# A change to a kernel

A Trainium2 kernel in Tile for eight cores. Each change is traced through the code before it is run; then its result is given, and at the end why.

## The inputs

From the reference program:

~~~python
D_MODEL = 1024
BATCH = 1
SEQ = 1024
DEPTH = 1
SSM_EXPAND = 2
SSM_D_INNER = SSM_EXPAND * D_MODEL
SSM_HEAD_DIM = 64
SSM_HEADS = SSM_D_INNER // SSM_HEAD_DIM
SSM_GROUPS = 8
SSM_STATE = 128
SSM_CONV = 4
SSM_CHUNK = 256
SSM_XBC = SSM_D_INNER + 2 * SSM_GROUPS * SSM_STATE
SC_WIDTH = D_MODEL
SC_CONV = 3
D_IN_PROJ = SSM_D_INNER + SSM_XBC + SSM_HEADS + 4 * SC_WIDTH
SPLIT_Z = SSM_D_INNER
SPLIT_XBC = SPLIT_Z + SSM_XBC
SPLIT_DT = SPLIT_XBC + SSM_HEADS
SPLIT_SCB = SPLIT_DT + SC_WIDTH
SPLIT_SCC = SPLIT_SCB + SC_WIDTH
SPLIT_SCX = SPLIT_SCC + SC_WIDTH
N_BRANCH = 2
DN_ALPHA = (2 * DEPTH) ** 0.25
DN_BETA = (8 * DEPTH) ** -0.25
LN_EPS = 1e-5
RMS_EPS = 1e-5
DT_MIN = 1e-3
DT_MAX = 1e-1
kernel_name = "hybrid_ssd_shortconv_gated_merge"
_drawn_inputs = setup_float32
def setup_float32(seed: int = 0) -> dict:
    key = jax.random.key(0)
    ks = jax.random.split(key, 20)
    f32 = jnp.float32
    nrm = lambda k, shape, sc: jax.random.normal(k, shape, f32) * sc
    u_dt = jax.random.uniform(ks[7], (DEPTH, SSM_HEADS), f32)
    dt0 = jnp.exp(u_dt * (math.log(DT_MAX) - math.log(DT_MIN)) + math.log(DT_MIN))
    dt_bias = dt0 + jnp.log(-jnp.expm1(-dt0))
    return {
        "x": nrm(ks[0], (BATCH, SEQ, D_MODEL), 1.0),
        "c": nrm(ks[1], (BATCH, D_MODEL), 1.0),
        "w_mod": nrm(ks[2], (DEPTH, D_MODEL, 3 * D_MODEL), 0.5 * D_MODEL ** -0.5),
        "b_mod": nrm(ks[3], (DEPTH, 3 * D_MODEL), 0.01),
        "w_in": nrm(ks[4], (DEPTH, D_MODEL, D_IN_PROJ), D_MODEL ** -0.5),
        "conv_ssm_w": nrm(ks[5], (DEPTH, SSM_CONV, SSM_XBC), SSM_CONV ** -0.5),
        "conv_ssm_b": nrm(ks[6], (DEPTH, SSM_XBC), 0.01),
        "dt_bias": dt_bias,
        "a_log": jnp.log(jax.random.uniform(ks[8], (DEPTH, SSM_HEADS), f32, 1.0, 16.0)),
        "d_skip": 1.0 + nrm(ks[9], (DEPTH, SSM_HEADS), 0.1),
        "ssm_norm_w": 1.0 + nrm(ks[10], (DEPTH, SSM_D_INNER), 0.1),
        "conv_sc_w": nrm(ks[11], (DEPTH, SC_CONV, SC_WIDTH), SC_CONV ** -0.5),
        "w_branch_a": nrm(ks[12], (DEPTH, SSM_D_INNER, D_MODEL), DN_BETA * SSM_D_INNER ** -0.5),
        "w_branch_b": nrm(ks[13], (DEPTH, SC_WIDTH, D_MODEL), DN_BETA * SC_WIDTH ** -0.5),
        "w_gate": nrm(ks[14], (DEPTH, D_MODEL, N_BRANCH * D_MODEL), D_MODEL ** -0.5),
        "b_gate": nrm(ks[15], (DEPTH, N_BRANCH * D_MODEL), 0.01),
        "w_out": nrm(ks[16], (DEPTH, D_MODEL, D_MODEL), DN_BETA * D_MODEL ** -0.5),
        "ln_g": 1.0 + nrm(ks[17], (DEPTH, D_MODEL), 0.1),
        "ln_b": nrm(ks[18], (DEPTH, D_MODEL), 0.01),
    }
def setup_float32(seed=0):
    import zlib
    import numpy as np
    out = dict(_drawn_inputs(seed))
    spreads = {}
    factors = {'b_mod': 8.0,
     'conv_ssm_b': 8.0,
     'd_skip': 8.0,
     'ssm_norm_w': 6.386,
     'b_gate': 30.065,
     'ln_b': 5.848}
    for name, (base, spread) in spreads.items():
        noise = np.random.default_rng([zlib.crc32(name.encode()), seed]).standard_normal(out[name].shape)
        drawn = base * np.exp(spread * noise) if base else spread * noise
        out[name] = __import__('jax').numpy.asarray(drawn.astype(out[name].dtype))
    for name, factor in factors.items():
        out[name] = (out[name] * factor).astype(out[name].dtype)
    return out
def setup_inputs():
    return {k: jnp.asarray(v).astype(jnp.bfloat16) for k, v in setup_float32(0).items()}
~~~

## The kernel

This version passes the check below. Parts that the changes do not touch are left out, as marked.

~~~python
import contextlib
import heapq
from concourse import mybir
import concourse.bass as bass
from concourse.libnrt import logical_to_physical_core_id, PhysicalAddress, get_fabric
A = mybir.AluOpType
AF = mybir.ActivationFunctionType
BF = mybir.dt.bfloat16
F32 = mybir.dt.float32
I32 = mybir.dt.int32
AX = mybir.AxisListType
SP = mybir.EngineType.SP
# ... lines 13 to 15 left out
def input_shard_spec():
    return {
        "c": (None, ALLC),
        "w_mod": (None, ALLC, None),
        "dt_bias": (None, ALLC),
        "a_log": (None, ALLC),
        "d_skip": (None, ALLC),
# ... lines 23 to 31 left out
    def __init__(self, tag, make):
        self.tag, self.make, self.tile, self.users = tag, make, None, []
    def __getitem__(self, i):
        if self.tile is None:
            self.tile = self.make()
        return self.tile[i]
class Plan:
# ... lines 39 to 45 stand in the diff
                deps.add(self.writer[k])
        for k in w:
            if k in self.writer:
                deps.add(self.writer[k])
            deps.update(self.readers.get(k, ()))
        n = len(self.ops)
        bufs = [k for k in (*r, *w) if isinstance(k, Buf)]
        for b in set(bufs):
            b.users.append(n)
        for k in r:
            self.readers.setdefault(k, []).append(n)
        for k in w:
            self.writer[k] = n
# ... lines 59 to 64 stand in the diff
        n = len(ops)
        succ = [[] for _ in range(n)]
        left = [len(o[3]) for o in ops]
        ready_at = [o[5] for o in ops]
        for i, o in enumerate(ops):
            for d in o[3]:
                succ[d].append(i)
# ... lines 72 to 77 stand in the diff
            if not left[i]:
                heapq.heappush(events, (ready_at[i], 0, i))
        while events:
            t = events[0][0]
            while events and events[0][0] <= t + 1e-9:
                _, kind, i = heapq.heappop(events)
                eng = ops[i][0]
                if kind == 0:
                    queue.setdefault(eng, []).append((ops[i][4], i))
                elif kind == 1:
                    busy[eng] = None
                    for b in ops[i][6]:
# ... lines 90 to 92 left out
                    for j in succ[i]:
                        left[j] -= 1
                        lag = (0.0 if eng == "T" else 0.1) if ops[j][0] == eng else 0.2
                        ready_at[j] = max(ready_at[j], t + lag)
                        if not left[j]:
                            heapq.heappush(events, (max(t, ready_at[j]), 0, j))
            for eng in sorted(queue):
                if busy.get(eng) is not None:
                    continue
                for item in sorted(queue[eng]):
                    i = item[1]
                    need = {}
                    for b in ops[i][6]:
                        if b not in held:
                            need[b.tag] = need.get(b.tag, 0) + 1
                    if any(free[g] < c for g, c in need.items()):
                        continue
                    for b in ops[i][6]:
                        if b not in held:
                            held.add(b)
                            free[b.tag] -= 1
                    queue[eng].remove(item)
# ... lines 115 to 121 stand in the diff
        for i in order:
            if ops[i][2] is not None:
                ops[i][2]()
        return order
def kernel(tc, ins, outs):
    nc = tc.nc
    groups = [list(range(8))]
    V, S, P, T, SY = nc.vector, nc.scalar, nc.gpsimd, nc.tensor, nc.sync
    def after(a, b, sync=True):
        kind = mybir.DependencyClass.Sync if sync else mybir.DependencyClass.NoSync
        tc.add_manual_dep(a.ins, b.ins.name, mybir.DependencyInfo(kind, mybir.DependencyReason.DATA))
    with tc.sbuf_pool(name="keep", bufs=1) as kp, \
            tc.sbuf_pool(name="work", bufs=2) as wp, \
            tc.psum_pool(name="ps", bufs=1) as pp, \
            tc.manual_schedule():
        def keep(name, shape, dt=BF):
            return kp.tile(shape, dt, name=name)
        def work(name, shape, dt=BF, bufs=2):
            return wp.tile(shape, dt, name=name, tag=name, bufs=bufs)
        def ps(tag, shape, dt=F32):
            return pp.tile(shape, dt, name="p_" + tag, tag=tag, bufs={"mm": 3, "tr": 2, "cs": 2, "y": 1}[tag])
# ... lines 143 to 145 left out
        uT = [ub[:, h] for h in range(2)]
        yrecv = [keep(f"yrecv{h}", [128, 8, 192]) for h in range(2)]
        wa_lo = keep("wa_lo", [128, 8, 1024])
        wa_hi = ub[:].rearrange("p h r f -> p (h r f)").rearrange("p (k n) -> p k n", k=8)
        wo = keep("wo", [128, 8, 1024])
        win = keep("win", [128, 10272])
        fin = [win[:, a:a + 8 * w].rearrange("p (r f) -> p r f", r=8)
# ... lines 153 to 159 stand in the diff
            gather_all = dict(repeat="R p f -> S p R f")
            wmod = wo[:, 0:3, :].rearrange("p a b -> p (a b)")
            xo = keep("xo", [128, 1024])
            ccol = keep("ccol", [128, 1])
# ... lines 164 to 181 stand in the diff
            slow = keep("slow", [128, 128])
            ones = keep("ones", [128, 128])
            P.memset(ones[:], 1.0)
            def select(dst, src, op, step=1):
                P.affine_select(out=dst, in_=src, pattern=[[step, 128]], compare_op=op, fill=0.0,
                                base=0, channel_multiplier=-step)
# ... lines 188 to 208 stand in the diff
            def load_wg(q, width=256):
                return SY.dma_start(out=wg[:, :, width * q:width * q + width],
# ... lines 211 to 243 stand in the diff
            warm_up(12)
            usend = keep("usend", [128, 2, 8, 64])
            for k in range(8):
                src = pts[k % 2][:, k // 2, :].rearrange("p (h t) -> p h t", h=2)
                if k % 2 == 0:
                    last_u = V.tensor_scalar(usend[:, :, k, :], src, ss_[:, 8 + k:9 + k], ss_[:, k:k + 1],
                                             op0=A.mult, op1=A.add)
# ... lines 251 to 262 stand in the diff
            for t in range(2):
                SY.dma_start(out=rows[4 * t:4 * t + 4, :], in_=cw[:, bass.ds(pid * 256 + 128 * t, 128)])
            SY.dma_start(out=rows[8:12, :], in_=cw[:, bass.ds(pid * 128 + 2048, 128)])
            SY.dma_start(out=rows[12:16, :], in_=cw[:, bass.ds(pid * 128 + 3072, 128)])
            SY.dma_start(out=rows[16:18, :], in_=cbi[bass.ds(pid * 256, 256)].rearrange("(k f) -> k f", f=128))
            SY.dma_start(out=rows[18:19, :], in_=cbi[bass.ds(pid * 128 + 2048, 128)].unsqueeze(0))
            SY.dma_start(out=rows[19:20, :], in_=cbi[bass.ds(pid * 128 + 3072, 128)].unsqueeze(0))
            SY.dma_start(out=rows[20:23, :], in_=ins["conv_sc_w"][0])
            SY.dma_start(out=rows[23:25, :], in_=ins["ssm_norm_w"][0].rearrange("(k f) -> k f", f=128))
            w_C, _ = load_win(3072, 5120, 128)
            w_sc = [load_win(4096 + 1024 * q, 6176 + 1024 * q, 128)[0] for q in range(4)]
            SY.dma_start(out=wmod[:, 2048:3072], in_=ins["w_mod"][0, :, 2048:3072])
# ... lines 275 to 281 stand in the diff
            for q in range(4):
                SY.dma_start(out=wb[:, 2 * q:2 * q + 2, :], in_=wbd[:, 2 * q:2 * q + 2, :])
            wad = ins["w_branch_a"][0].rearrange("(k p) n -> p k n", p=128)
            for q in range(4):
                SY.dma_start(out=wa_lo[:, 2 * q:2 * q + 2, :], in_=wad[:, 2 * q:2 * q + 2, :])
            lng = keep("lng", [128, 768])
            lnb = keep("lnb", [128, 768])
            for w, off in ((512, 0), (256, 512)):
                n = 1024 // w
                for c in range(n):
                    rs = slice(128 // n * c, 128 // n * (c + 1))
                    for t, nm in ((lng, "ln_g"), (lnb, "ln_b")):
                        SY.dma_start(out=t[rs, off:off + w],
                                     in_=ins[nm][0:1, w * c:w * c + w].broadcast_to([128 // n, w]))
            select(triu[:], ones[:], A.is_ge)
            select(slow[:], ones[:], A.is_gt, -1)
# ... lines 298 to 300 left out
            P.memset(cx[:, 0:2], 0.0)
            pairs = {}
            for w in (512, 256):
                m = pairs[w] = keep(f"pair{w}", [128, 128], F32)
                P.memset(m[:], 0.0)
                step = 128 * w // 1024
                for base in range(step - 128, 128, step):
                    P.affine_select(out=m[:], in_=m[:], pattern=[[1, 128]], compare_op=A.not_equal,
                                    fill=w / 1024, base=base, channel_multiplier=-1)
            epsm = keep("epsm", [128, 128], F32)
            P.memset(epsm[:], 1e-5 / ALPHA ** 2 / 128)
            eps3 = keep("eps3", [128, 3], F32)
            P.memset(eps3[:], 0.0)
            P.memset(eps3[:, 1:2], 1.0)
            th = keep("gth", [128, 16, 128])
            hvf = keep("hvf", [128, 12], F32)
            ea = keep("ea", [128, 4], F32)
            dsk = keep("dsk", [128, 4])
            zg = keep("zg", [128, 8, 256])
            dtv = keep("dtv", [128, 8, 4], F32)
# ... lines 321 to 326 left out
            L = keep("L", [128, 8, 4, 128])
            edt = keep("edt", [128, 3, 8, 4], F32)
            tob = keep("tob", [128, 8, 4])
            wx = [w_xs[:, :, 0:128], w_xs[:, :, 128:256], w_B, w_C]
# ... lines 331 to 335 left out
            gbc = xn
            ots = [keep("ot0", [128, 512])] + [keep(f"ot1{q}", [128, 256]) for q in range(2)]
            caps = {"mm": 3, "tr": 2, "cs": 2, "y": 1}
            sbuf_caps = {"b512": 7, "rh": 4, "xb": 2, "cbm": 2, "M": 2, "xdt": 2, "xw": 2, "state": 3,
                         "sd": 1, "y0": 2, "y1": 2, "sq": 1, "yn": 2, "dg": 2, "mb": 1, "ma": 2, "mx": 1, "tiny": 8}
            plan = Plan({**caps, **sbuf_caps})
            op = plan.op
            def pbuf(tag, shape, dt=F32):
                return Buf(tag, lambda: ps(tag, shape, dt))
            def sbuf(tag, shape, dt=BF):
# ... lines 346 to 355 stand in the diff
            def gate_tile(m):
                q = m // 2
                if m % 2 == 0:
                    gate_ps[q] = pbuf("mm", [128, 2, 128])
                p = gate_ps[q]
                def mms():
                    for k in range(8):
                        T.matmul(p[:, m % 2, :], wg[:, k, 128 * m:128 * m + 128], usend[:, :, k, :],
                                 start=k == 0, stop=k == 7)
                op("T", 0.55, mms, r=[f"wg{m // 2}"], w=[p])
                if m % 2 == 1:
                    op("V", 0.33, lambda: V.tensor_tensor(
# ... lines 368 to 388 stand in the diff
                        skip[:, t, :].rearrange("p (a b) -> p a b", a=2), ident[:].rearrange("p (a b) -> p a b", a=2),
                        dsk[:, 2 * t:2 * t + 2].unsqueeze(2).broadcast_to([128, 2, 64]), op=A.mult),
                       r=["dsk"], w=["skip"])
                p = pbuf("cs", [128, 25], BF)
                op("T", 0.12, lambda: T.transpose(p[:, :], rows[:], ident[0:25, 0:25]), r=["rows"], w=[p])
# ... lines 394 to 412 stand in the diff
                    rh = sbuf("rh", [128, 4, 128])
# ... lines 414 to 436 stand in the diff
                acc = b512()
                op("S", 0.66, lambda: S.activation(acc[:, :], p[:, :], AF.Identity, scale=cxw[t][3], bias=cxb[t]),
                   r=[p, "col"], w=[acc])
                if h:
                    op("S", 0.48, lambda: S.activation(raw[t][:, 3:515], p[:, :], AF.Copy), r=[p], w=[("raw", t)])
                    for k in (2, 1, 0):
                        op("V", 0.66, lambda k=k: V.scalar_tensor_tensor(
                            acc[:, :], raw[t][:, k:k + 512], cxw[t][k], acc[:, :], op0=A.mult, op1=A.add),
                           r=[("raw", t)], w=[acc])
                else:
                    for k in (2, 1, 0):
                        n = 3 - k
                        op("V", 0.66, lambda k=k, n=n: V.scalar_tensor_tensor(
                            acc[:, n:512], p[:, 0:512 - n], cxw[t][k], acc[:, n:512], op0=A.mult, op1=A.add),
# ... lines 451 to 460 stand in the diff
                c = b512()
                op("S", 0.48, lambda: S.activation(c[:, :], pc[:, :], AF.Copy), r=[pc], w=[c])
                px = proj(w_sc[2], "w_sc", h)
                op("V", 0.6, lambda: V.tensor_tensor(cx[:, 2 + o:2 + o + 512], px[:, :], c[:, :], op=A.mult),
                   r=[px, c], w=[("cx", h)])
                acc = b512()
                cxs = [("cx", g) for g in range(h + 1)]
                op("S", 0.7, lambda: S.activation(acc[:, :], cx[:, o:o + 512], AF.Copy, scale=scw[:, 0:1]),
                   r=[*cxs, "col"], w=[acc])
                for k in range(1, 3):
                    op("V", 0.66, lambda k=k: V.scalar_tensor_tensor(
                        acc[:, :], cx[:, o + k:o + k + 512], scw[:, k:k + 1], acc[:, :], op0=A.mult, op1=A.add),
# ... lines 473 to 479 stand in the diff
                    ysend[h][:, :, 2, :], pb[:, :].rearrange("p (s t) -> p s t", t=64),
                    acc[:, :].rearrange("p (s t) -> p s t", t=64), op=A.mult), r=[pb, acc], w=[("ysend", h, "v")])
            states = {}
            def hb(ap, n=64):
                return ap.unsqueeze(2).broadcast_to([128, 4, n])
            def chunk(j):
                cs, hh = slice(128 * j, 128 * j + 128), j // 4
                ptr = pbuf("tr", [128, 3, 128], BF)
                def transposes():
                    for q, t in enumerate((0, 1, 2)):
                        T.transpose(ptr[:, q, :], act[t][:, cs], ident[:])
                op("T", 0.21, transposes, r=[("act", t, hh) for t in range(3)], w=[ptr])
# ... lines 492 to 494 left out
                op("S", 0.37, lambda: S.activation(xb[:, :, :], ptr[:, :, :], AF.Copy), r=[ptr], w=[xb])
                op("V", 0.33, lambda: V.tensor_tensor(xdt[:, :, :], x4(), hb(dth[:, j, :]), op=A.mult),
                   r=[xb, "dth"], w=[xdt])
                op("P", 0.57, lambda: P.tensor_tensor(xw[:, :, :], xdt[:, :, :], hb(tob[:, j, :]), op=A.mult),
                   r=[xdt, "tob"], w=[xw])
                pcs, cbm, M = pbuf("cs", [128, 128]), sbuf("cbm", [128, 128]), sbuf("M", [128, 4, 128])
                op("T", 0.07, lambda: T.matmul(pcs[:, :], act[2][:, cs], act[3][:, cs], start=True, stop=True),
                   r=[("act", 2, hh), ("act", 3, hh)], w=[pcs])
                op("V", 0.2, lambda: V.tensor_tensor(cbm[:, :], pcs[:, :], triu[:], op=A.mult), r=[pcs], w=[cbm])
                op("V", 0.335, lambda: V.tensor_tensor(
                    M[:, :, :], L[:, j], cbm[:, :].unsqueeze(1).broadcast_to([128, 4, 128]), op=A.mult),
                   r=[cbm, ("L", j)], w=[M])
                if j < 7:
                    psn, st = pbuf("cs", [128, 4, 64]), sbuf("state", [128, 4, 64])
                    states[j] = st
                    op("T", 0.13, lambda: T.matmul(psn[:, :, :], xb[:, 2, :], xw[:, :, :], start=True, stop=True),
                       r=[xb, xw], w=[psn])
                    if j > 0:
                        sd, old = sbuf("sd", [128, 4, 64], F32), states[j - 1]
                        op("P", 0.57, lambda: P.tensor_tensor(sd[:, :, :], old[:, :, :], hb(edt[:, 1, j, :]),
                                                              op=A.mult), r=[old, "edt"], w=[sd])
                        op("V", 0.33, lambda: V.tensor_tensor(st[:, :, :], psn[:, :, :], sd[:, :, :], op=A.add),
                           r=[psn, sd], w=[st])
                    else:
                        op("V", 0.25, lambda: V.tensor_copy(st[:, :, :], psn[:, :, :]), r=[psn], w=[st])
# ... lines 520 to 533 left out
                    op("V", 0.33, lambda: V.tensor_tensor(y0[:, :, :], py[:, 1], hb(edt[:, 0, j, :]), op=A.mult),
                       r=[py, "edt"], w=[y0])
                    op("V", 0.33, lambda: V.tensor_tensor(y1[:, :, :], py[:, 0], y0[:, :, :], op=A.add),
                       r=[py, y0], w=[y1])
                else:
                    op("V", 0.33, lambda: V.tensor_copy(y1[:, :, :], py[:, 0]), r=[py], w=[y1])
                yb, sq = ybufs[hh][:, j % 4, :], sbuf("sq", [128, 256])
                op("P", 0.57, lambda: P.tensor_tensor(yb, y1[:, :, :].rearrange("p a b -> p (a b)"), zg[:, j, :],
                                                     op=A.mult), r=[y1, ("zg", j)], w=[("yb", j)])
                op("S", 0.3, lambda: S.activation(sq[:, :], yb, AF.Square, accum_out=sums[hh][:, j % 4:j % 4 + 1]),
                   r=[("yb", j)], w=[sq, ("ss", j)])
            def half_out(h):
                ve, r = sbuf("tiny", [128, 8], F32), sbuf("tiny", [128, 8], F32)
                op("V", 0.1, lambda: V.tensor_scalar(ve[:, 0:4], sums[h][:], 1.0 / 256, 1e-5, op0=A.mult, op1=A.add),
                   r=[("ss", j) for j in range(4 * h, 4 * h + 4)], w=[ve])
                op("P", 1.0, lambda: P.tensor_tensor(r[:, 0:4], ve[:, 0:4], mhalf[:], op=A.pow), r=[ve], w=[r])
# ... lines 550 to 552 left out
                    op("V", 0.2, lambda jj=jj, yn=yn: V.tensor_scalar(
                        yn[:, :], ybufs[h][:, jj, :], r[:, jj:jj + 1], None, op0=A.mult),
                       r=[r, ("yb", 4 * h + jj)], w=[yn])
# ... lines 556 to 559 left out
                for c in range(2):
                    op("S", 0.6, lambda c=c: S.activation(
                        ysend[h][:, :, c, :], pt[:, c, :].rearrange("p (s t) -> p s t", t=64),
                        AF.Copy, scale=nrm[:, c:c + 1]), r=[pt, "col"], w=[("ysend", h, c)])
                op("P", 0.1, lambda: broadcast(3 + h, yrecv[h][:], ysend[h][:].rearrange("p s c t -> p s (c t)"),
                                               rearrange="R P S F -> S P R F"),
                   r=[("ysend", h, q) for q in (0, 1, "v")], w=["sent", ("sent", h)])
                op("X", 4.0, None, r=[("sent", h)], w=[("yrecv", h)])
            def residual_gate():
                p = pbuf("cs", [128, 8])
                def mms():
                    for j in range(8):
                        T.matmul(p[:, j:j + 1], wmod[:, 2048 + 128 * j:2176 + 128 * j], ccol[:], start=True, stop=True)
                op("X", 0.0, None, w=["wmod2"], nb=21.0)
                op("T", 0.2, mms, r=["wmod2"], w=[p])
                op("V", 0.1, lambda: V.tensor_copy(modv[:, 16:24], p[:, :]), r=[p], w=["modv"])
                op("P", 0.1, lambda: broadcast(5, gatall[:], modv[:, 16:24], **gather_all), r=["modv"], w=["sent"])
                op("X", 12.0, None, r=["sent"], w=["gatall"])
                op("X", 0.0, None, w=[("wo", k) for k in range(4, 8)], nb=26.0)
                def load():
                    for q in range(2):
                        SY.dma_start(out=wo[:, 2 * q:2 * q + 2, :], in_=wod[:, 2 * q:2 * q + 2, :])
                op("SP", 3.3, load, r=["modv"], w=["wo_issue"], nb=36.0)
                op("X", 8.0, None, r=["wo_issue"], w=[("wo", k) for k in range(4)])
            def gate_row():
                op("V", 0.15, lambda: V.tensor_reduce(gat[:], gatall[:].rearrange("p r f -> p f r"), axis=AX.X,
                                                      op=A.add), r=["gatall"], w=["gat"])
                op("V", 0.1, lambda: V.tensor_tensor(gat[:], gat[:], col2[:, 16:24], op=A.add), w=["gat"])
                for c in range(2):
                    pgb = pbuf("mm", [128, 4, 128])
                    for k in range(4):
                        dg = sbuf("dg", [128, 128])
                        op("V", 0.16, lambda c=c, k=k, dg=dg: V.tensor_scalar(
                            dg[:, :], ident[:], gat[:, 4 * c + k:4 * c + k + 1], None, op0=A.mult),
                           r=["gat"], w=[dg])
                        op("T", 0.1, lambda k=k, dg=dg, pgb=pgb: T.matmul(pgb[:, k, :], ones[:], dg[:, :],
                                                                         start=True, stop=True), r=[dg], w=[pgb])
                    op("S", 0.48, lambda c=c, pgb=pgb: S.activation(
# ... lines 598 to 608 stand in the diff
                ts = slice(64 * h, 64 * h + 64)
# ... lines 610 to 621 stand in the diff
                   r=[pb] + [("th", q) for q in range(4, 8)], w=[mb])
# ... lines 623 to 635 stand in the diff
                    op("V", 0.17, lambda ma=ma, gs=gs: V.tensor_tensor(mx[:, gs, :], ma[:, :, :], mb[:, gs, :],
                                                                       op=A.add), r=[ma, mb, mx], w=[(mx, g)])
                if h == 0:
                    finish(0, mx, pa, ts, 64, 0, 0)
                else:
                    finish(1, mx, pa, slice(64, 96), 32, 0, 512)
                    finish(2, mx, pa, slice(96, 128), 32, 32, 512)
            def finish(i, mx, pa, ts, nt, t0, off):
                n = 128 // nt
                w = 1024 // n
                po = pbuf(("y", "mm", "tr")[i], [128, w])
                def residual():
                    for c in range(n):
                        T.matmul(po[nt * c:nt * c + nt, :], ident[:, ts], xo[:, w * c:w * c + w],
                                 start=True, stop=False, tile_position=(0, nt * c))
                def out_mm(k0):
                    for k in range(k0, k0 + 4):
                        for c in range(n):
                            T.matmul(po[nt * c:nt * c + nt, :], mx[:, k, t0:t0 + nt], wo[:, k, w * c:w * c + w],
                                     start=False, stop=k == 7, tile_position=(0, nt * c))
                op("T", 0.3, residual, r=[pa], w=[po])
                for k0 in (0, 4):
                    op("T", 1.05 * w / 512, lambda k0=k0: out_mm(k0),
                       r=[mx, (mx, k0 // 4)] + [("wo", k) for k in range(k0, k0 + 4)], w=[po])
                d = w / 512
                s6, s3, ms, var, r, t = (sbuf("tiny", [128, 8], F32) for _ in range(6))
                t = b512()
                pst = pbuf("cs", [128, 3])
                op("T", 0.1, lambda: T.matmul(pst[:, :], epsm[:], eps3[:], start=True, stop=False), r=[pa], w=[pst])
                op("V", 0.6 * d, lambda: V.bn_stats(s6[:, 0:6], po[:, :]), r=[po], w=[s6])
                op("V", 0.1, lambda: V.bn_aggr(s3[:, 0:2], s6[:, 0:6]), r=[s6], w=[s3])
                op("V", 0.07, lambda: V.tensor_scalar(s3[:, 2:3], s3[:, 0:1], -1.0, None, op0=A.mult), w=[s3])
                op("V", 0.07, lambda: V.scalar_tensor_tensor(s3[:, 1:2], s3[:, 0:1], s3[:, 0:1], s3[:, 1:2],
                                                             op0=A.mult, op1=A.add), w=[s3])
                op("T", 0.2, lambda: T.matmul(pst[:, :], pairs[w][:], s3[:, 0:3], start=False, stop=True),
                   r=[s3], w=[pst])
                op("V", 0.1, lambda: V.tensor_copy(ms[:, 0:3], pst[:, :]), r=[pst], w=[ms])
                op("V", 0.1, lambda: V.scalar_tensor_tensor(var[:, 0:1], ms[:, 0:1], ms[:, 2:3], ms[:, 1:2],
                                                            op0=A.mult, op1=A.add), r=[ms], w=[var])
                op("P", 0.5, lambda: P.tensor_tensor(r[:, 0:1], var[:, 0:1], mhalf[:, 0:1], op=A.pow),
                   r=[var], w=[r])
                ot = ots[i]
                op("V", 0.66 * d, lambda: V.scalar_tensor_tensor(
                    t[:, 0:w], po[:, :], ms[:, 0:1], lng[:, off:off + w], op0=A.subtract, op1=A.mult),
                   r=[po, ms], w=[t], late=1)
                op("V", 0.66 * d, lambda: V.scalar_tensor_tensor(
                    ot[:], t[:, 0:w], r[:, 0:1], lnb[:, off:off + w], op0=A.mult, op1=A.add),
                   r=[t, r], w=[("ot", i)], late=1)
                op("P", 0.5, lambda: store(i), r=[("ot", i), "sent"], w=["gather"])
            gather = []
            def store(i):
                if not gather:
                    stack.close()
                    gather.append(stack.enter_context(
                        tc.collective(replica_groups=groups, shared_outs=fin, sems=3, stream="gather")))
                cg, ot, fi = gather[0], ots[i], fin[i]
                recv = cg.sems[i]
                for arm in tc.SwitchCoreId([POOL]):
# ... lines 694 to 697 left out
                    cg.remote_dma(fi[:, r, :], ot[:], remote_sem=recv, pid=root.pnc, routing_id=root.rid,
                                  dma_engine_mask=route_mask(arm.pa, root))
# ... lines 700 to 705 left out
                else:
                    od = outs[0][0].rearrange("(h r q t) (c f) -> h q c t r f", h=2, r=8, q=2, c=4)[1, i - 1]
                n = 2 if i == 0 else 4
                for c in range(n):
                    (SY, S)[c % 2].dma_start(out=od[c], in_=fi[128 // n * c:128 // n * (c + 1), :, :])
            def load_wa_hi():
# ... lines 712 to 734 stand in the diff
            residual_gate()
            plan.prio = 4
            for t in (2, 3, 0, 1):
                conv_x(t, 1)
            silu_z(1)
# ... lines 740 to 746 stand in the diff
            plan.prio = 2
            half_out(0)
            plan.prio = 6
            shortconv(1)
            plan.prio = 2
# ... lines 752 to 758 stand in the diff
            plan.prio = 9
            merge(0)
            plan.prio = 10
            merge(1)
            plan.run()
~~~

## The check

Each version is built for the chip and then run in the instruction-level simulator with its race detector on. The run must end, and the outputs must be finite and agree with the reference within bounds. A version can fail by a data race, a semaphore race, a deadlock, NaN or inf, wrong values, a read of memory that it has not written, or a refusal by the build. The simulator fills memory that was never written with NaN and refuses most reads of bytes that still belong to an earlier tile. Tile gives a tile its slot at its first write; tiles of one tag take their slots in the order in which the code first writes them, while other ready work may be reordered; a deadlock over slots is found when the kernel is built. The race detector takes semaphore waits and drains, with what follows from them, as order. Queue order serves between TensorE's matmuls and transposes, except in the row-tile case below; on another engine it does not order a compute instruction's write after an earlier compute instruction's read, whatever the distance. It also counts as data races, when nothing orders them, two engines on one PSUM bank and 32-partition quadrant, reads included; two matmuls from different row tiles of one tiling mode into one bank and quadrant; and two Pool instructions in which different Q7 cores both read or both write the same 16 partitions, the cores being counted from each operand's start partition. A wait on an engine's compute instruction covers its earlier compute instructions. Most reads of SBUF or PSUM bytes last written under another tensor's name are refused, padding included.

## Change 1, to the kernel above

~~~diff
--- before.py
+++ after.py
@@ -39,7 +39,8 @@
     def __init__(self, slots):
         self.ops, self.writer, self.readers, self.slots = [], {}, {}, slots
         self.prio = 0
-    def op(self, eng, dur, fn, r=(), w=(), nb=0.0, late=0):
+        self.tables = {}
+    def op(self, eng, dur, fn, r=(), w=(), nb=0.0, late=0, tab=None):
         deps = set()
         for k in r:
             if k in self.writer:
@@ -59,6 +60,8 @@
             self.readers[k] = []
         deps.discard(n)
         self.ops.append((eng, dur, fn, deps, (self.prio + late, n), nb, set(bufs)))
+        if tab:
+            self.tables[n] = tab
         return n
     def run(self):
         ops = self.ops
@@ -72,6 +75,7 @@
         free = dict(self.slots)
         held, remaining = set(), {}
         queue, busy, events, order = {}, {}, [], []
+        table, idle_from = "E", 0.0
         for i, o in enumerate(ops):
             for b in o[6]:
                 remaining[b] = len(b.users)
@@ -115,7 +119,13 @@
                     order.append(i)
                     if eng != "X":
                         busy[eng] = i
-                    heapq.heappush(events, (t + ops[i][1], 1, i))
+                    dur = ops[i][1]
+                    if eng == "S":
+                        if table not in self.tables.get(i, table):
+                            table = self.tables[i][0]
+                            dur += max(0.0, 1.28 - (t - idle_from))
+                        idle_from = t + dur
+                    heapq.heappush(events, (t + dur, 1, i))
                     if eng != "X":
                         break
         assert len(order) == n, "the plan cannot run"
@@ -153,7 +163,7 @@
                for a, w in ((0, 512), (4096, 256), (6144, 256))]
         shared = [modall[:], gatall[:]] + uT + [t[:] for t in yrecv]
         with contextlib.ExitStack() as stack:
-            cc = stack.enter_context(tc.collective(replica_groups=groups, shared_outs=shared, sems=6))
+            cc = stack.enter_context(tc.collective(replica_groups=groups, shared_outs=shared, sems=7))
             def broadcast(slot, out, src, **kw):
                 inc = cc.remote_dma_broadcast_einops(out, src, remote_sem=cc.sems[slot], **kw)
                 cc.wait_inc(cc.sems[slot], inc, acquire=[out])
@@ -164,18 +174,15 @@
             S.dma_start(out=wmod[:, 0:1024], in_=ins["w_mod"][0, :, 0:1024])
             S.dma_start(out=ccol[:], in_=ins["c"].rearrange("o p -> p o"))
             S.dma_start(out=wmod[:, 1024:2048], in_=ins["w_mod"][0, :, 1024:2048])
-            rows2 = keep("rows2", [40, 128])
-            S.dma_start(out=rows2[0:24, :], in_=ins["b_mod"][0].rearrange("(k f) -> k f", f=128))
-            S.dma_start(out=rows2[24:40, :], in_=ins["b_gate"][0].rearrange("(k f) -> k f", f=128))
             pid = SY.partition_id()
-            for h in range(2):
-                SY.dma_start(out=xo[64 * h:64 * h + 64, :], in_=ins["x"][0, bass.ds(pid * 64 + 512 * h, 64), :])
+            SY.dma_start(out=xo[:].rearrange("(h t) d -> h t d", h=2),
+                         in_=ins["x"][0].rearrange("(h q) d -> h q d", h=2)[:, bass.ds(pid * 64, 64), :])
             win_d = ins["w_in"][0].rearrange("(k p) n -> p k n", p=128)
             def load_win(off, base, n):
                 t = win[:, off:off + 8 * n].rearrange("p (k n) -> p k n", k=8)
                 return t, SY.dma_start(out=t, in_=win_d[:, :, bass.ds(pid * n + base, n)])
             w_z = win[:, 8192:10272].rearrange("p (k n) -> p k n", k=8)
-            SY.dma_start(out=w_z[:, :, 0:256], in_=win_d[:, :, bass.ds(pid * 256, 256)])
+            SY.dma_start(out=w_z[:, 0:4, 0:256], in_=win_d[:, 0:4, bass.ds(pid * 256, 256)])
             SY.dma_start(out=w_z[:, :, 256:260], in_=win_d[:, :, bass.ds(pid * 4 + 6144, 4)])
             ident = keep("ident", [128, 128])
             triu = keep("triu", [128, 128])
@@ -188,21 +195,21 @@
             select(ident[:], ones[:], A.is_equal)
             warm = keep("warm", [128, 1])
             S.activation(warm[:], ones[:, 0:1], AF.Identity)
+            rows2 = keep("rows2", [40, 128])
+            S.dma_start(out=rows2[0:24, :], in_=ins["b_mod"][0].rearrange("(k f) -> k f", f=128))
+            S.dma_start(out=rows2[24:40, :], in_=ins["b_gate"][0].rearrange("(k f) -> k f", f=128))
             mhalf = keep("mhalf", [128, 4], F32)
             P.memset(mhalf[:], -0.5)
-            def rsqrt(v, n):
-                y = work("rs_y", [128, 4], F32)
-                P.tensor_tensor(y[:, 0:n], v, mhalf[:, 0:n], op=A.pow)
-                return y[:, 0:n]
             p_warm = ps("y", [128, 128])
             def warm_up(n):
                 for _ in range(n):
                     T.matmul(p_warm[:], ident[:], ones[:], start=True, stop=True)
             p_mod = ps("cs", [128, 24])
             modv = keep("modv", [128, 24], F32)
+            warm_up(12)
             for j in range(16):
                 T.matmul(p_mod[:, j:j + 1], wmod[:, 128 * j:128 * j + 128], ccol[:], start=True, stop=True)
-            modv_i = S.activation(modv[:, 0:16], p_mod[:, 0:16], AF.Copy)
+            modv_i = V.tensor_copy(modv[:, 0:16], p_mod[:, 0:16])
             broadcast(0, modall[:], modv[:, 0:16], **gather_all)
             wg = keep("wg", [128, 8, 2048])
             wgd = ins["w_gate"][0].rearrange("(k p) n -> p k n", p=128)
@@ -211,33 +218,29 @@
                                     in_=wgd[:, :, width * q:width * q + width])
             after(load_wg(0), modv_i)
             load_wg(1)
-            load_wg(2)
-            hv = keep("hv", [128, 12])
-            for q, nm in enumerate(("dt_bias", "a_log", "d_skip")):
-                SY.dma_start(out=hv[:, 4 * q:4 * q + 4], in_=ins[nm][0:1, :].broadcast_to([128, 4]))
-            warm_up(30)
+            SY.dma_start(out=w_z[:, 4:8, 0:256], in_=win_d[:, 4:8, bass.ds(pid * 256, 256)])
+            warm_up(38)
             st = keep("ln_st", [128, 12], F32)
             mv = keep("ln_mv", [128, 2], F32)
             for q in range(2):
                 V.bn_stats(st[:, 6 * q:6 * q + 6], xo[:, 512 * q:512 * q + 512])
             V.bn_aggr(mv[:], st[:])
-            V.tensor_scalar(mv[:, 1:2], mv[:, 1:2], 1e-5, None, op0=A.add)
-            r = rsqrt(mv[:, 1:2], 1)
-            xn = keep("xn", [128, 1024])
-            nmr = keep("nmr", [128, 1], F32)
-            V.scalar_tensor_tensor(nmr[:], mv[:, 0:1], -1.0, r, op0=A.mult, op1=A.mult)
-            V.tensor_scalar(xn[:, 0:640], xo[:, 0:640], mv[:, 0:1], r, op0=A.subtract, op1=A.mult)
-            S.activation(xn[:, 640:1024], xo[:, 640:1024], AF.Identity, scale=r, bias=nmr[:])
-            pts = [ps("tr", [128, 4, 128], BF) for _ in range(2)]
-            for k in range(8):
-                T.transpose(pts[k % 2][:, k // 2, :], xn[:, 128 * k:128 * k + 128], ident[:])
+            r = keep("ln_r", [128, 1], F32)
+            P.tensor_scalar(r[:], mv[:, 1:2], 1e-5, -0.5, op0=A.add, op1=A.pow)
             p_r2 = ps("cs", [128, 40], BF)
             T.transpose(p_r2[:], rows2[:], ident[0:40, 0:40])
             col2 = keep("col2", [128, 40], F32)
             V.tensor_copy(col2[:], p_r2[:])
             V.tensor_scalar(col2[:, 8:16], col2[:, 8:16], 1.0, None, op0=A.add)
-            bgb = keep("bgb", [128, 16])
-            V.tensor_copy(bgb[:], col2[:, 24:40])
+            warm_up(8)
+            xn = keep("xn", [128, 1024])
+            nmr = keep("nmr", [128, 1], F32)
+            V.scalar_tensor_tensor(nmr[:], mv[:, 0:1], -1.0, r[:], op0=A.mult, op1=A.mult)
+            V.tensor_scalar(xn[:, 0:640], xo[:, 0:640], mv[:, 0:1], r[:], op0=A.subtract, op1=A.mult)
+            S.activation(xn[:, 640:1024], xo[:, 640:1024], AF.Identity, scale=r[:], bias=nmr[:])
+            pts = [ps("tr", [128, 4, 128], BF) for _ in range(2)]
+            for k in range(8):
+                T.transpose(pts[k % 2][:, k // 2, :], xn[:, 128 * k:128 * k + 128], ident[:])
             ss_ = keep("ss_", [128, 16], F32)
             V.tensor_reduce(ss_[:], modall[:].rearrange("p r f -> p f r"), axis=AX.X, op=A.add)
             V.tensor_tensor(ss_[:], ss_[:], col2[:, 0:16], op=A.add)
@@ -251,12 +254,20 @@
                 else:
                     last_us = S.activation(usend[:, :, k, :], src, AF.Identity, scale=ss_[:, 8 + k:9 + k],
                                  bias=ss_[:, k:k + 1])
-            for h in range(2):
-                broadcast(1 + h, uT[h], usend[:, h].rearrange("p k t -> p (k t)"), **gather_all)
+            for k, slot in ((0, 1), (4, 6)):
+                broadcast(slot, uT[0][:, :, 64 * k:64 * k + 256],
+                          usend[:, 0, k:k + 4].rearrange("p k t -> p (k t)"), **gather_all)
+            broadcast(2, uT[1], usend[:, 1].rearrange("p k t -> p (k t)"), **gather_all)
+            bgb = keep("bgb", [128, 16])
+            V.tensor_copy(bgb[:], col2[:, 24:40])
             uv = [u.rearrange("p r (k t) -> p r k t", t=64) for u in uT]
-            w_xs, ld = load_win(0, 2048, 256)
-            after(ld, last_u)
-            after(ld, last_us)
+            hv = keep("hv", [128, 12])
+            for q, nm in enumerate(("dt_bias", "a_log", "d_skip")):
+                ld = SY.dma_start(out=hv[:, 4 * q:4 * q + 4], in_=ins[nm][0:1, :].broadcast_to([128, 4]))
+                if q == 0:
+                    after(ld, last_u)
+                    after(ld, last_us)
+            w_xs, _ = load_win(0, 2048, 256)
             w_B, _ = load_win(2048, 4096, 128)
             rows = keep("rows", [25, 128])
             cw, cbi = ins["conv_ssm_w"][0], ins["conv_ssm_b"][0]
@@ -275,7 +286,7 @@
             wod = ins["w_out"][0].rearrange("(k p) n -> p k n", p=128)
             SY.dma_start(out=wo[:, 4:6, :], in_=wod[:, 4:6, :])
             SY.dma_start(out=wo[:, 6:8, :], in_=wod[:, 6:8, :])
-            for q in range(3, 8):
+            for q in range(2, 8):
                 load_wg(q)
             wb = keep("wb", [128, 8, 1024])
             wbd = ins["w_branch_b"][0].rearrange("(k p) n -> p k n", p=128)
@@ -346,10 +357,10 @@
                 return Buf(tag, lambda: work(tag, shape, dt, bufs=sbuf_caps[tag]))
             def b512():
                 return sbuf("b512", [128, 512])
-            arrivals = {"u0": 4.5, "u1": 7.5, "w_xs": 9.5, "w_B": 11.0, "rows": 12.0, "w_C": 14.0, "w_sc": 20.0,
+            arrivals = {"u0": 3.0, "u0b": 4.5, "u1": 7.5, "w_xs": 9.5, "w_B": 11.0, "rows": 12.0, "w_C": 14.0, "w_sc": 20.0,
                         "wb": 36.0, "wa_lo": 42.0, "hv": 6.0}
             for q in range(8):
-                arrivals[f"wg{q}"] = 0.3 + 1.6 * (q == 2) if q < 3 else 16.0 + 1.6 * q
+                arrivals[f"wg{q}"] = 0.0 if q < 2 else 17.5 + 1.6 * q
             for name, at in arrivals.items():
                 op("X", 0.0, None, w=[name], nb=at)
             gate_ps = {}
@@ -368,21 +379,22 @@
                         p[:, :, :], p[:, :, :],
                         bgb[:, 2 * q:2 * q + 2].unsqueeze(2).broadcast_to([128, 2, 128]), op=A.add), w=[p])
                     op("S", 0.29, lambda: S.activation(th[:, 2 * q:2 * q + 2, :], p[:, :, :], AF.Tanh, scale=0.5),
-                       r=[p], w=[("th", q)])
+                       r=[p], w=[("th", q)], tab="EU")
             def z_tile(j):
                 p = pbuf("mm", [128, 260])
-                def mms():
-                    for k in range(8):
+                def mms(k0):
+                    for k in range(k0, k0 + 4):
                         for c in range(2):
                             T.matmul(p[64 * c:64 * c + 64, :], uv[j // 4][:, 2 * (j % 4) + c, k, :], w_z[:, k, :],
                                      start=k == 0, stop=k == 7)
-                op("T", 1.06, mms, r=[f"u{j // 4}"], w=[p])
+                for k0 in (0, 4):
+                    op("T", 0.53, lambda k0=k0: mms(k0), r=["u0b" if j < 4 and k0 else f"u{j // 4}"], w=[p])
                 op("V", 0.33, lambda: V.tensor_copy(zg[:, j, :], p[:, 0:256]), r=[p], w=[("zg", j)])
                 op("V", 0.09, lambda: V.tensor_tensor(dtv[:, j, :], p[:, 256:260], hvf[:, 0:4], op=A.add),
                    r=[p, "hvf"], w=[("dtv", j)])
             def small_inputs():
                 op("V", 0.1, lambda: V.tensor_copy(hvf[:], hv[:]), r=["hv"], w=["hvf"])
-                op("S", 1.4, lambda: S.activation(ea[:], hvf[:, 4:8], AF.Exp), r=["hvf"], w=["ea", "table"])
+                op("S", 0.1, lambda: S.activation(ea[:], hvf[:, 4:8], AF.Exp), r=["hvf"], w=["ea", "table"], tab="E")
                 op("V", 0.1, lambda: V.tensor_copy(dsk[:], hvf[:, 8:12]), r=["hvf"], w=["dsk"])
                 for t in range(2):
                     op("P", 0.4, lambda t=t: P.tensor_tensor(
@@ -394,19 +406,19 @@
                 op("V", 0.1, lambda: V.tensor_copy(col[:], p[:, :]), r=[p], w=["col"])
             def decays():
                 dts = [("dtv", j) for j in range(8)]
-                op("S", 0.2, lambda: S.activation(dtv[:], dtv[:], AF.Softplus), r=["ea"], w=[*dts, "table"])
+                op("S", 0.2, lambda: S.activation(dtv[:], dtv[:], AF.Softplus), r=["ea"], w=[*dts, "table"], tab="P")
                 op("V", 0.1, lambda: V.scalar_tensor_tensor(
                     am[:], dtv[:], -1.0, ea[:].unsqueeze(1).broadcast_to([128, 8, 4]), op0=A.mult, op1=A.mult),
                    r=[*dts, "ea"], w=["am"])
                 op("V", 0.09, lambda: V.tensor_copy(dth[:], dtv[:]), r=dts, w=["dth"])
                 warm2 = keep("warm2", [128, 1])
-                op("S", 1.4, lambda: S.activation(warm2[:], ones[:, 0:1], AF.Exp), w=["table"])
+                op("S", 0.1, lambda: S.activation(warm2[:], ones[:, 0:1], AF.Exp), w=["table"], tab="E")
                 p2 = pbuf("cs", [128, 3, 8, 4])
                 def sums_of_a():
                     for q, m in enumerate((triu, ones, slow)):
                         T.matmul(p2[:, q], m[:], am[:], start=True, stop=True)
                 op("T", 0.1, sums_of_a, r=["am"], w=[p2])
-                op("S", 0.2, lambda: S.activation(edt[:], p2[:, :, :, :], AF.Exp), r=[p2], w=["edt", "table"])
+                op("S", 0.2, lambda: S.activation(edt[:], p2[:, :, :, :], AF.Exp), r=[p2], w=["edt", "table"], tab="E")
                 op("V", 0.1, lambda: V.tensor_copy(tob[:], edt[:, 2]), r=["edt"], w=["tob"])
             def decay_matrices(js):
                 for j in js:
@@ -414,23 +426,23 @@
                     def make_rh(eng, rh=rh, j=j):
                         eng.tensor_tensor(rh[:, :, :], triu[:].unsqueeze(1).broadcast_to([128, 4, 128]),
                                           am[:, j, :].unsqueeze(2).broadcast_to([128, 4, 128]), op=A.mult)
-                    if j in (1, 2, 4, 5, 6, 7):
+                    if j in (1, 2, 4, 5, 7):
                         op("P", 1.0, lambda f=make_rh: f(P), r=["am"], w=[rh])
                     else:
                         op("V", 0.6, lambda f=make_rh: f(V), r=["am"], w=[rh])
                     pseg = pbuf("cs", [128, 4, 128])
                     op("T", 0.26, lambda pseg=pseg, rh=rh: T.matmul(pseg[:, :, :], slow[:], rh[:, :, :],
                                                                     start=True, stop=True), r=[rh], w=[pseg])
-                    op("S", 0.48 + (1.3 if j == 4 else 0.0),
+                    op("S", 0.48,
                        lambda pseg=pseg, j=j: S.activation(L[:, j], pseg[:, :, :], AF.Exp), r=[pseg],
-                       w=[("L", j), "table"])
+                       w=[("L", j), "table"], tab="E")
             def proj(w, wname, h):
                 p = pbuf("mm", [128, 512])
                 def mms(k0):
                     for k in range(k0, k0 + 4):
                         T.matmul(p[:, :], w[:, k, :], uv[h][:, :, k, :], start=k == 0, stop=k == 7)
                 for k0 in (0, 4):
-                    op("T", 1.05, lambda k0=k0: mms(k0), r=[wname, f"u{h}"], w=[p])
+                    op("T", 1.05, lambda k0=k0: mms(k0), r=[wname, f"u{h}", "u0b"], w=[p])
                 return p
             def conv_x(t, h):
                 p = proj(wx[t], ("w_xs", "w_xs", "w_B", "w_C")[t], h)
@@ -451,10 +463,10 @@
                            r=[p], w=[acc])
                     op("V", 0.08, lambda: V.tensor_copy(raw[t][:, 0:3], p[:, 509:512]), r=[p], w=[("raw", t)])
                 op("S", 0.52, lambda: S.activation(act[t][:, 512 * h:512 * h + 512], acc[:, :], AF.Silu),
-                   r=[acc, "table"], w=[("act", t, h)])
+                   r=[acc, "table"], w=[("act", t, h)], tab="U")
             def silu_z(h):
                 op("S", 0.95, lambda: S.activation(zg[:, 4 * h:4 * h + 4, :], zg[:, 4 * h:4 * h + 4, :], AF.Silu),
-                   r=["table"], w=[("zg", j) for j in range(4 * h, 4 * h + 4)])
+                   r=["table"], w=[("zg", j) for j in range(4 * h, 4 * h + 4)], tab="U")
             def shortconv(h):
                 o = 512 * h
                 pc = proj(w_sc[1], "w_sc", h)
@@ -473,7 +485,7 @@
                        r=cxs, w=[acc])
                 pg = proj(w_sc[3], "w_sc", h)
                 g = b512()
-                op("S", 0.48, lambda: S.activation(g[:, :], pg[:, :], AF.Silu), r=[pg, "table"], w=[g])
+                op("S", 0.48, lambda: S.activation(g[:, :], pg[:, :], AF.Silu), r=[pg, "table"], w=[g], tab="U")
                 op("V", 0.33, lambda: V.tensor_tensor(acc[:, :], g[:, :], acc[:, :], op=A.mult), r=[g], w=[acc])
                 pb = proj(w_sc[0], "w_sc", h)
                 op("V", 0.6, lambda: V.tensor_tensor(
@@ -598,11 +610,10 @@
                         gbc[:, 512 * c:512 * c + 512], pgb[:, :, :].rearrange("p a b -> p (a b)"), AF.Copy,
                         scale=0.5 / ALPHA), r=[pgb], w=[("gbc", c)])
             def scale_wo():
-                for k in (4, 5, 6, 7, 0, 1, 2, 3):
+                for k in range(8):
                     for c in range(2):
-                        eng, e, dur = (P, "P", 1.1) if k >= 4 else (V, "V", 0.34)
                         cc_ = slice(512 * c, 512 * c + 512)
-                        op(e, dur, lambda k=k, cc_=cc_, eng=eng: eng.tensor_tensor(
+                        op("V", 0.34, lambda k=k, cc_=cc_: V.tensor_tensor(
                             wo[:, k, cc_], wo[:, k, cc_], gbc[:, cc_], op=A.mult),
                            r=[("gbc", c)], w=[("wo", k)])
             def merge(h):
@@ -610,12 +621,12 @@
                 yr = yrecv[h][:].rearrange("p r (c t) -> p r c t", t=64)
                 pb = pbuf("mm", [128, 8, 64])
                 def yb_mm(m0):
-                    for m in range(m0, m0 + 4):
+                    for m in range(m0, m0 + 2):
                         for r in range(8):
                             T.matmul(pb[:, m, :], wb[:, r, 128 * m:128 * m + 128], yr[:, r, 2, :],
                                      start=r == 0, stop=r == 7)
-                for m0 in (0, 4):
-                    op("T", 1.0, lambda m0=m0: yb_mm(m0), r=["wb", ("yrecv", h)], w=[pb])
+                for m0 in (0, 2, 4, 6):
+                    op("T", 0.53, lambda m0=m0: yb_mm(m0), r=["wb", ("yrecv", h)], w=[pb])
                 mb, mx = sbuf("mb", [128, 8, 64]), sbuf("mx", [128, 8, 64])
                 op("V", 0.6, lambda: V.scalar_tensor_tensor(mb[:, :, :], th[:, 8:16, ts], 1.0, pb[:, :, :],
                                                             op0=A.add, op1=A.mult),
@@ -623,13 +634,13 @@
                 for g in range(2):
                     pa, ma, gs = pbuf("mm", [128, 4, 64]), sbuf("ma", [128, 4, 64]), slice(4 * g, 4 * g + 4)
                     def ya_mm(m0, pa=pa, g=g):
-                        for m in range(m0, m0 + 2):
+                        for m in range(m0, m0 + 1):
                             cs = slice(512 * g + 128 * m, 512 * g + 128 * m + 128)
                             for k in range(16):
                                 T.matmul(pa[:, m, :], (wa_lo if k < 8 else wa_hi)[:, k % 8, cs],
                                          yr[:, k // 2, k % 2, :], start=k == 0, stop=k == 15)
-                    for m0 in (0, 2):
-                        op("T", 1.05, lambda m0=m0, f=ya_mm: f(m0), r=["wa_lo", "wa_hi", ("yrecv", h)], w=[pa])
+                    for m0 in range(4):
+                        op("T", 0.53, lambda m0=m0, f=ya_mm: f(m0), r=["wa_lo", "wa_hi", ("yrecv", h)], w=[pa])
                     op("V", 0.33, lambda pa=pa, ma=ma, gs=gs: V.scalar_tensor_tensor(
                         ma[:, :, :], th[:, gs, ts], 1.0, pa[:, :, :], op0=A.add, op1=A.mult),
                        r=[pa] + [("th", q) for q in range(4)], w=[ma])
@@ -712,23 +723,21 @@
                 def load():
                     for q in range(4):
                         SY.dma_start(out=wa_hi[:, 2 * q:2 * q + 2, :], in_=wad[:, 8 + 2 * q:10 + 2 * q, :])
-                op("SP", 6.4, load, r=["wo_issue"], w=["u0", "u1", "wa_issue"])
+                op("SP", 6.4, load, r=["wo_issue"], w=["u0", "u0b", "u1", "wa_issue"])
                 op("X", 2.0, None, r=["wa_issue"], w=["wa_hi"])
             plan.prio = 0
-            for m in range(6):
+            for m in range(4):
                 gate_tile(m)
             small_inputs()
             for j in range(8):
                 z_tile(j)
             plan.prio = 1
             decays()
-            decay_matrices(range(4))
+            decay_matrices(range(8))
             plan.prio = 3
             for t in (2, 3, 0, 1):
                 conv_x(t, 0)
             silu_z(0)
-            plan.prio = 3.5
-            decay_matrices(range(4, 8))
             plan.prio = 2
             for j in range(4):
                 chunk(j)
@@ -740,7 +749,7 @@
             plan.prio = 2
             for j in range(4, 8):
                 chunk(j)
-            plan.prio = 4.5
+            plan.prio = 7.5
             gate_row()
             plan.prio = 5
             shortconv(0)
@@ -752,7 +761,7 @@
             load_wa_hi()
             half_out(1)
             plan.prio = 7
-            for m in range(6, 16):
+            for m in range(4, 16):
                 gate_tile(m)
             plan.prio = 8
             scale_wo()
~~~

### Trace

1. The diff, hunk by hunk.
   - `op`, `__init__`, `run`: a `tab` argument, `self.tables`, and a modelled table-switch time for "S".
   - `sems=6` becomes `sems=7`.
   - `rows2` loads move after the `warm` activation. `xo` is loaded by one DMA. `w_z[:, :, 0:256]` is split into k 0:4 now and 4:8 later.
   - `rsqrt` is removed and `warm_up(12)` is added. `modv` is copied by V.
   - `load_wg(2)` and `hv` move later. `r` becomes `ln_r`, made by `P.tensor_scalar`. `col2` moves before `xn`, and `bgb` moves later.
   - The `uT[0]` broadcast is split over slots 1 and 6. `hv` carries the `after` edges instead of `w_xs`.
   - `load_wg` runs over 2..7. Arrivals gain `u0b`.
   - `z_tile` is split in two T operations. `tab` labels are added, and `rh` for j=6 goes to V. `proj` reads `u0b`.
   - `scale_wo` is all V, in order 0..7. `yb_mm` and `ya_mm` are cut finer. `wa_issue` writes `u0b`.
   - Gates 0..3 come first and 4..15 later. Decay matrices run over 0..7 at once. `gate_row` has priority 7.5.

2. Plan code. Does an operation without `tab` misbehave? `self.tables.get(i, table)` returns `table` itself, so the test is false. For "EU" with table "P", `self.tables[i][0]` is "E". Softplus sets "P", then `warm2` sets "E". Modelled time changes, and with it the order may; the plan's dependencies do not.

3. Semaphores. Slots used are 0, 1, 6, 2, 3, 4 (`3 + h`) and 5, which is seven distinct indices for `sems=7`. Each has one broadcast and one `wait_inc`. Each `wait_inc` takes the whole `inc` that its broadcast returns, so a wait that two broadcasts could meet would need a shared slot, and slot 6 is nobody else's.

4. Split broadcast. `uT[0]` is `ub[:, 0]`, viewed in `uv` as `p r (k t)` with t=64, so [128, 8, 512].
   - k=0 writes 0:256 and k=4 writes 256:512. Each source `usend[:, 0, k:k+4]` flattens to [128, 256], so shapes agree and the halves cover 512.
   - `acquire=[out]` names the same half that the matmuls read: `uv[0][:, r, 0..3, :]` is the first and 4..7 the second.
   - All `usend` writes precede in program order.
   - `wa_hi` overwrites `ub` later. Can that load be planned before a split matmul? `load` writes "u0", "u0b" and "u1", so every z and `proj` reader is a predecessor, and Tile orders the bytes as well.

5. `z_tile`. `p` is [128, 260] F32, 1040 bytes, in one bank.
   - k0=0 runs k=0..3 with `start=k == 0`; c=0 writes partitions 0–63 and c=1 writes 64–127. Each start clears only its own two quadrants.
   - k0=4 runs k=4..7 with start false and stop at 7. Other T work in between goes to other banks, so the written bits stand.
   - The second operation also has `w=[p]`, so it follows the first, and V's read follows it. `w_z` k=4..7 has its own DMA before the plan, under the same `win` name, and columns 256:260 are still loaded whole.

6. Finer merge loops. `yb_mm(m0)` for 0, 2, 4, 6 covers m 0..7; `ya_mm` for 0..3 covers m 0..3. Each m completes its group (r 0..7, k 0..15) before the next start clears the bank's bits. Data are not cleared, so earlier columns survive.

7. Norm start. `P.tensor_scalar(r[:], mv[:,1:2], 1e-5, -0.5, add, pow)` computes (var+eps)^-0.5, SBUF to SBUF, as the old pair did. Does anything need eps inside `mv`? Later uses read only `mv[:, 0:1]`. `r[:]` is [128,1] F32, legal as scale. No printed line calls `rsqrt` any more.

8. Tags before the plan. "cs" has two slots: `p_mod`, then `p_r2`. "tr" has two: `pts`. "y" has `p_warm`, which only T writes. V reading `p_mod` is in a different bank from `p_r2`. `ones` and `ident` are written before the earlier `warm_up(12)`. `modv[:, 16:24]` written later is disjoint from the broadcast 0:16.

9. Moved loads. `rows2` is loaded before its transpose. `hv` is loaded before `small_inputs`. `bgb` is written before any gate operation. Gates m=0..3 read wg0 and wg1; wg2 is loaded by `range(2, 8)` ahead of gate 4 in program order. `w_xs` follows `hv` on SY, so the removed `after` edges guard no bytes: `win[:, 0:2048]` has no earlier user.

10. Slots and cycles. Decay matrices 4..7 now precede Silu through "table". Can conv accumulators starve them? They need "rh" and "cs"; conv holds "b512" and "mm". A "cs" holder before that is released by V or S copies that need neither. `chunk` takes "cs" for `pcs` only after `act`, hence after all `L`. No cycle appears. `gate_row` at 7.5 feeds `scale_wo`, and `mx`-times-`wo` reads `("wo", k)` after the V scaling.

11. `scale_wo`. k=0..3 wait for the reload; k=4..7 then follow on V. In-place bf16 SBUF operands are legal, and `gbc` halves are keyed by c.

12. The `xo` DMA. Destination `xo[:].rearrange("(h t) d -> h t d", h=2)` is [2, 64, 1024], with dim 0 stepping 64 partitions and dim 1 stepping one. Source row h*512 + pid*64 + t maps to partition 64h+t, the same map as the two old DMAs. Does the partition split harm? The Trainium skill's DMA page warns that an SBUF-side pattern whose non-leading dim steps whole partitions builds, yet on the chip is addressed inside the row of dim 0. Taken literally, t=1..63 would run 2 KiB per step past `xo`. The (h, t) pair walks partitions 0..127 with one uniform step, so it folds to [row, 128], unlike a transposed split. The printed lines do not show whether the pattern is folded before issue. This stays open.

13. Weighing. Semaphores, slots, PSUM groups and first writes all close. The riskiest new access is the `xo` destination. Its index map is right and its 128 partitions fold to a single step, which is what closes it as values; the literal addressing warning remains the main way to fail, as stray or unwritten bytes. If the fold holds, the forecast is a pass, with moderate confidence.

Verdict before the run: it passes the check (chance of passing: 62 in 100).

### Result

The version was refused by the build.

~~~text
AssertionError: tensor_scalar on nc.gpsimd: op0=add and op1=pow must each be one of bypass, add, subtract, mult, max, min, is_equal, is_gt, is_ge, is_le, is_lt, the Pool engine's TENSOR_SCALAR op set (neuron-cc: NCC_IXCG966 "Instruction engine check failed (Pool)"; a bit-vector op pair is a Vector-engine-only form there, NCC_IBIR766). not_equal and the bit-vector ops run on nc.vector.tensor_scalar; divide, pow, mod and abs_max on neither engine's tensor_scalar
~~~

## Trying a fix

The message refuses a `tensor_scalar` on `nc.gpsimd` with op0=add and op1=pow. The only printed Pool call with that pair is the new `P.tensor_scalar(r[:], mv[:, 1:2], 1e-5, -0.5, op0=A.add, op1=A.pow)`. Its add is in the listed Pool set; its pow is not, and the message allows pow on neither engine's `tensor_scalar`, so moving the line to V is no cure. Before the change, V added 1e-5 and `rsqrt` took the power by `P.tensor_tensor` against `mhalf`. The change fused the two. The repair can supply the add, then the power as a tensor-tensor operation into `ln_r`. `mhalf` is still filled above, and `half_out` and `finish` already use that pow form. No other printed `tensor_scalar` has pow.

~~~diff
--- before.py
+++ after.py
@@ -227,5 +227,6 @@
             V.bn_aggr(mv[:], st[:])
             r = keep("ln_r", [128, 1], F32)
-            P.tensor_scalar(r[:], mv[:, 1:2], 1e-5, -0.5, op0=A.add, op1=A.pow)
+            V.tensor_scalar(mv[:, 1:2], mv[:, 1:2], 1e-5, None, op0=A.add)
+            P.tensor_tensor(r[:], mv[:, 1:2], mhalf[:, 0:1], op=A.pow)
             p_r2 = ps("cs", [128, 40], BF)
             T.transpose(p_r2[:], rows2[:], ident[0:40, 0:40])
~~~

The add follows `V.bn_aggr`, and Tile orders the Pool read of `mv[:, 1:2]` after it. Both operands of the power are [128, 1] F32 and start at partition 0, and later lines read only `mv[:, 0:1]`. No tile or slot is added. The build stopped at this call, so the plan, the split broadcast and the simulated `xo` load are still untried; they carry the remaining risk. A pass is more likely than not. Chance of passing: 70 in 100.

The patched version was refused by the build.

~~~text
ValueError: I-123: the build refuses the DMA traced at kernel.py:178. Dim 1 of its destination access pattern on xo_116, [[65536, 2], [32768, 2], [1, 32768]] ([step, count] in elements), steps 32 partitions, but only dim 0's step may select partitions of SB. Step partitions in dim 0 only: reorder the other side of the copy instead, or issue one DMA for each step of dim 1.
~~~

### A second try, on top of the first

The first fault is gone: the build now gets past the pow and shows a fault it had hidden, the one that step 12 left open. The message names `xo_116`. Its row is 1024 elements, so dim 0 steps 65536 / 1024 = 64 partitions and dim 1 steps 32768 / 1024 = 32; the last dim runs over 32 rows. The 2 x 64 rows of `xo[:].rearrange("(h t) d -> h t d", h=2)` were thus not folded into one partition dim, and dim 1 may not select partitions. The change set this off by fusing the two `xo` loads. A repair needs a destination whose rows are dim 0 alone. The source has a gap between its halves, so one DMA for each h is the plain way. No other printed SBUF operand of a changed load splits its partitions.

~~~diff
--- before.py
+++ after.py
@@ -176,6 +176,6 @@
             S.dma_start(out=wmod[:, 1024:2048], in_=ins["w_mod"][0, :, 1024:2048])
             pid = SY.partition_id()
-            SY.dma_start(out=xo[:].rearrange("(h t) d -> h t d", h=2),
-                         in_=ins["x"][0].rearrange("(h q) d -> h q d", h=2)[:, bass.ds(pid * 64, 64), :])
+            for h in range(2):
+                SY.dma_start(out=xo[64 * h:64 * h + 64, :], in_=ins["x"][0, bass.ds(pid * 64 + 512 * h, 64), :])
             win_d = ins["w_in"][0].rearrange("(k p) n -> p k n", p=128)
             def load_win(off, base, n):
~~~

Each destination is now 64 consecutive rows of `xo`, stepped by dim 0, and row 512h + 64 pid + t still lands on partition 64h + t. The two loads write disjoint halves and together all 128 partitions, in the form that the passing kernel used. What remains is whatever these two refusals hid: the split broadcast over slots 1 and 6, the slots under the new priorities, and races. The hand trace closed these, so a pass is likely. Chance of passing: 80 in 100.

The patched version passed the check.

The second build had the first repair alone and got past the pow line; the second repair was tried only on top of it. The patched version was not run on a chip. Each refused form is gone, so the patch cures both faults. It gives up the fused Pool instruction and the single `xo` load, and keeps the rest of the change. The message also offers reordering the other side of the copy.

## Why change 1 failed

The first rule comes from the message: both ops of a Pool `tensor_scalar` must lie in a listed set, and the assertion depends on neither values nor schedule. Before the change the pow stood in a `P.tensor_tensor`, a different instruction.

The second rule is that an SBUF side of a DMA may select partitions by dim 0 alone. The Trainium skill's DMA page has the same rule, and exempts only a destination walked through a shape register; that the build refuses the pattern is known from the message. One uniform step over all 128 rows is not enough while the pattern still carries them in more than one dim. The old loop gave each DMA a plain run of 64 rows.

On a chip. The build refuses this version, so no program exists and nothing reaches a chip.

The trace in hindsight. Step 7 went wrong. It checked memory space, shape, dtype and arithmetic, and passed the Pool line "as the old pair did". Equal arithmetic was taken for equal legality; whether Pool's `tensor_scalar` takes pow was never asked.

The printed code gave the hint. Every other pow in it is a `P.tensor_tensor` against `mhalf`, a tile kept only to hold -0.5: in `rsqrt`, in `half_out` and in `finish`. The additions in front of the first two stand in separate V `tensor_scalar` lines. Code that keeps a constant tile where an immediate would do suggests a restricted form. The op set itself is known from the message.

Step 12 recalled the right warning for the `xo` destination, but stated that the (h, t) pair "folds to [row, 128]" before it left open whether that happens before issue. Step 13 then leaned on the claim that its "128 partitions fold to a single step", and the second message refutes that. The step ranked this access as the main risk, rightly, but expected stray or unwritten bytes, where the build refused the pattern. The first refusal had hidden the second, so a pass was out of reach by either line alone.

Step 11 has k=4..7 follow k=0..3 on V. No dependency of the plan asks for that: each scaling depends on `gbc` and on its own `("wo", k)`, and `run` takes whichever is ready. The slip did not bear on the result.

To carry over. When a change fuses two instructions into one `tensor_scalar` on Pool, check each of its two ops against that instruction's op set, not only the arithmetic; pow is accepted in a Pool `tensor_tensor` of this kernel and, by the message, refused in the `tensor_scalar` of Pool and of Vector alike. When it fuses DMAs or otherwise changes an SBUF-side access pattern of one, check that dim 0 alone selects the partitions on the SBUF side, and do not count on a fold.
